# Eight-stage mixed network: retention, PEER experts, attention, feed-forward, recurrent mixer

A Trainium2 kernel in raw Bass, and a series of changes to it. Each change is traced through the code, then its result is given.

The kernel carries 256 tokens of width 1024 in the SBUF tensor `x` through retention, two PEER stages, differential attention, two feed-forward stages, a mixer and a final norm. Python code records instructions in four queues (`PE`, `DV`, `PL`, `AC`). Each `put` stores explicit waits, adds a wait on its predecessor when the queue is chained and not `free`, and returns a token of semaphore and count. Weight tiles stream by DMA through a ring of `NR` slots, matmuls write eight PSUM banks handed out in turn, and `b.free` holds the token that the next user of a bank must wait for. `flow()` is run twice, first to collect the tile list into `plan` and then, with counts and queues cleared, to fill the queues that the engine blocks emit.

## The inputs

The reference program's inputs, by name, type and shape:

~~~text
x: float32 [1, 256, 1024]
ret_w_in: float32 [1, 1024, 6144]
ret_w_out: float32 [1, 2048, 1024]
kv_w: float32 [1024, 2048]
diff_w_q: float32 [1, 1024, 1024]
diff_lambda: float32 [1, 4, 64]
diff_subln_g: float32 [1, 128]
diff_w_out: float32 [1, 1024, 1024]
peer_w_q: float32 [2, 1024, 2048]
peer_subkeys: float32 [2, 8, 2, 128, 128]
peer_u: float32 [2, 16384, 1024]
peer_v: float32 [2, 16384, 1024]
ln_g: float32 [2, 2, 1024]
ln_b: float32 [2, 2, 1024]
ffn1_norm_2: float32 [1, 1024]
ffn1_w1_2: float32 [1, 1024, 2816]
ffn1_w3_2: float32 [1, 1024, 2816]
ffn1_w2_2: float32 [1, 2816, 1024]
mix_norm_2: float32 [1, 1024]
w_in_2: float32 [1, 1024, 5288]
shift_mu_2: float32 [1, 1696]
rwkv_w0_2: float32 [1, 512]
rwkv_w_up_2: float32 [1, 32, 512]
rwkv_a0_2: float32 [1, 512]
rwkv_a_up_2: float32 [1, 32, 512]
rwkv_g_up_2: float32 [1, 96, 512]
rwkv_k_k_2: float32 [1, 512]
rwkv_k_a_2: float32 [1, 512]
rwkv_r_k_2: float32 [1, 8, 64]
rwkv_lnx_g_2: float32 [1, 512]
rwkv_lnx_b_2: float32 [1, 512]
rwkv_proj_2: float32 [1, 512, 1024]
fox_f_bias_2: float32 [1, 8]
fox_q_norm_2: float32 [1, 64]
fox_k_norm_2: float32 [1, 64]
fox_proj_2: float32 [1, 512, 1024]
w_out_2: float32 [1, 1024, 1024]
ffn2_norm_2: float32 [1, 1024]
ffn2_w1_2: float32 [1, 1024, 2816]
ffn2_w3_2: float32 [1, 1024, 2816]
ffn2_w2_2: float32 [1, 2816, 1024]
final_norm_2: float32 [1024]
~~~

## The kernel

This version passes the check below. Parts that the changes do not touch are left out, as marked.

~~~python
import math
from contextlib import ExitStack
import numpy as np
import concourse.bass as bass
from concourse import mybir
F32 = mybir.dt.float32
U32 = mybir.dt.uint32
FR = mybir.dt.float32r
ALU = mybir.AluOpType
ACT = mybir.ActivationFunctionType
AX = mybir.AxisListType.X
T = 256
DM = 1024
UNIT = 1024
NR = 4
NH = 3
ALPHA = 4.0 ** 0.25
LN_EPS = 1e-5
LNX_EPS = 64e-5
RMS_EPS = 1e-6
NEG = -1e30
ACT_ONEHOTS = 3
LAM_INIT = 0.8 - 0.6 * math.exp(-0.3)
COLS = {}
# ... lines 25 to 29 left out
NCOL = _n
CON = {}
# ... lines 32 to 36 left out
NCON = _n
RT = 512 + 512 + 4 * 384
MK = 64 * 9
class Queue:
    def __init__(self, sem, chain):
        self.sem, self.chain = sem, chain
        self.n = 0
        self.ops = []
        self.free = False
    def put(self, fn, waits, sig=True):
        waits = list(waits)
        if self.chain and self.n and not self.free:
            waits.append((self.sem, self.n))
        if sig:
            self.n += 1
        self.ops.append((waits, fn, self.sem if sig else None))
        return (self.sem, self.n)
# ... lines 54 to 63 left out
class Elem(Queue):
    def tt(self, out, a, b, op, *w):
        return self.put(lambda e: e.tensor_tensor(out, a, b, op), w)
    def ts(self, out, a, s1, s2, op0, op1, *w):
        if s2 is None:
            return self.put(lambda e: e.tensor_scalar(out, a, s1, None, op0), w)
        return self.put(lambda e: e.tensor_scalar(out, a, s1, s2, op0, op1), w)
    def stt(self, out, a, s, b, op0, op1, *w):
        return self.put(lambda e: e.scalar_tensor_tensor(out=out, in0=a, scalar=s, in1=b, op0=op0, op1=op1), w)
    def copy(self, out, a, *w):
        return self.put(lambda e: e.tensor_copy(out, a), w)
    def set(self, out, v, *w):
        return self.put(lambda e: e.memset(out, v), w)
    def red(self, out, a, op, *w):
        return self.put(lambda e: e.tensor_reduce(out, a, AX, op), w)
    def recip(self, out, a, *w):
        return self.put(lambda e: e.reciprocal(out, a), w)
    def bn(self, out, a, *w):
        return self.put(lambda e: e.bn_stats(out, a), w)
    def bna(self, out, a, *w):
        return self.put(lambda e: e.bn_aggr(out, a), w)
    def max8(self, out, a, *w):
        return self.put(lambda e: e.max(out, a), w)
    def idx8(self, out, m, a, *w):
        return self.put(lambda e: e.max_index(out, m, a), w)
    def rep8(self, out, m, a, *w):
        return self.put(lambda e: e.match_replace(out, m, a, -3e38), w)
    def scan(self, out, a, b, *w):
        return self.put(lambda e: e.tensor_tensor_scan(out, a, b, 0.0, ALU.mult, ALU.add), w)
class Scalar(Queue):
    def act(self, out, a, f, *w, bias=0.0, scale=1.0, acc=None):
        if acc is None:
            return self.put(lambda e: e.activation(out, a, f, bias=bias, scale=scale), w)
        return self.put(lambda e: e.activation(out, a, f, bias=bias, scale=scale, accum_out=acc), w)
    def copy(self, out, a, *w):
        return self.put(lambda e: e.activation(out, a, ACT.Copy), w)
class Tensor(Queue):
    def mark(self):
        return (self.sem, self.n)
    def mm(self, out, l, r, start, stop, *w, sig=False):
        return self.put(lambda e: e.matmul(out, l, r, start=start, stop=stop), w, sig)
    def tr(self, out, a, ident, *w, sig=False):
        return self.put(lambda e: e.transpose(out, a, ident), w, sig)
class Bank:
    def __init__(self, t):
        self.ap = t[:, :]
        self.free = ()
def b3(ap, shape, at):
    return ap.unsqueeze(at).broadcast_to(shape)
def program(nc, A, out):
    ctx = ExitStack()
    with ctx:
        def sb(name, n):
            return ctx.enter_context(nc.sbuf_tensor(name, [128, n], F32))
        def sem(name):
            return ctx.enter_context(nc.semaphore(name))
        def both(name, n):
            at = -(-nc.sbuf_base // 32) * 32
            t = sb(name, n)
            return t, nc.alloc_sbuf_tensor_at(name + "_r", [128, n], FR, offset=at)
        def sbr(name, n):
            return ctx.enter_context(nc.sbuf_tensor(name, [128, n], FR))
        W, WF = both("W", 32768)
# ... lines 127 to 130 left out
        xt = sb("x", 2048)
        gbt = xTt[:, 0:2048]
        con = sb("con", NCON)
        col = sb("col", NCOL)
        small = sb("small", 128)
        selT = sb("selT", 768)
        nselt = sb("nsel", 256)
        nsel = nselt[:, :]
        oht, ohr = both("oht", 2048)
        xT = xTr[:, :].rearrange("p (c t) -> p c t", c=8)
        x = xt[:, :].rearrange("p (a d) -> p a d", a=2)
        banks = [Bank(ctx.enter_context(nc.psum_tensor(f"ps{i}", [128, 512], F32))) for i in range(8)]
        PE = Tensor(sem("s_pe"), False)
        DV = Elem(sem("s_dve"), True)
        PL = Elem(sem("s_pool"), True)
        AC = Scalar(sem("s_act"), True)
        def C(name, w=None):
            o = CON[name]
            return con[:, o:o + (w or {"ident": 128, "iota": 128, "causal": 256, "dcos": 16, "dsin": 16,
                                       "mhalf": 8, "bdones": 128, "eye2": 64}[name])]
        ident = C("ident")
        def pc(name, i=0, rows=slice(0, 128)):
            return col[rows, COLS[name] + i:COLS[name] + i + 1]
        top = [0]
        def alloc(n, at=None):
            if at is not None:
                top[0] = at
            o = top[0]
            top[0] += n
            assert top[0] <= 32768, top[0]
            return W[:, o:o + n]
        def parts(chunks):
            o = top[0]
            alloc(chunks * 512)
            return WF[:, o:o + chunks * 512].rearrange("p (c t) -> p c t", c=chunks)
        nb = [0]
        pool = [list(range(8))]
        def bank():
            b = banks[pool[0][nb[0] % len(pool[0])]]
            nb[0] += 1
            return b
# ... lines 172 to 183 left out
        end_waits = []
        def load(pairs, *w):
            s = load_sems[nl[0]]
            nl[0] += 1
            for i, (o, a) in enumerate(pairs):
                def go(e, o=o, a=a):
                    e.dma_start(o, a).then_inc(s, 16)
                PL.ops.append((list(w) if i == 0 else [], go, None))
            return (s, 16 * len(pairs))
# ... lines 193 to 199 left out
        def as32(ap):
            return ap.bitcast(F32)
        def arrive(i):
            return (sem_ring[i % NR], 16 * (i // NR + 1))
# ... lines 204 to 242 left out
        def to_parts(src, nchunk, dst, waits, gain=None):
            for c in range(0, nchunk, 2):
                b = bank()
                k = 0
                for j in range(2):
                    for tt in range(2):
                        t = PE.tr(b.ap[:, j * 256 + tt * 128:j * 256 + tt * 128 + 128], src(tt, c + j), ident,
                                  *(list(waits) + list(b.free) if k == 0 else []), sig=k == 3)
                        k += 1
                pv = b.ap.rearrange("p (j t) -> p j t", j=2)
                if gain is None:
                    e = AC.copy(dst[:, c:c + 2, 0:256], pv, t)
                    e = DV.tt(dst[:, c:c + 2, 256:512], pv, as32(dst[:, c:c + 2, 0:256]), ALU.subtract, e)
                else:
                    for j in range(2):
                        e = AC.act(dst[:, c + j, 0:256], pv[:, j, :], ACT.Identity, t, scale=pc(gain, c + j))
                    for j in range(2):
                        e = DV.stt(dst[:, c + j, 256:512], pv[:, j, :], pc(gain, c + j),
                                   as32(dst[:, c + j, 0:256]), ALU.mult, ALU.subtract, e)
                b.free = (e,)
            return [e]
        def mat_t(src, waits):
            n, (h, l), arr = take(src)
            b = bank()
            for k in range(8):
                PE.mm(b.ap, h[:, k * 128:k * 128 + 128], xT[:, k, :], k == 0, False,
                      *((arr, *waits, *b.free) if k == 0 else ()))
                tok = PE.mm(b.ap[:, 0:256], l[:, k * 128:k * 128 + 128], xT[:, k, 0:256], False, k == 7, sig=k == 7)
            used[n] = tok
            return b, tok
        HS = [oht[:, 0:256], oht[:, 256:512]]
# ... lines 274 to 276 left out
        def halves(out, b, tok, *w):
            u = hn[0] % 2
            hn[0] += 1
            t = AC.copy(hs[u], b.ap[:, 256:512], tok, *hs_used[u])
            t = DV.tt(out, b.ap[:, 0:256], hs[u], ALU.add, t, *w)
            hs_used[u] = (t,)
            b.free = (t,)
            return t
# ... lines 285 to 301 left out
        def mat_out(srcs, lhs, waits, prep=None):
            bs = [bank() for _ in range(4)]
            n_ = len(srcs)
            pt = prep(0) if prep else None
            for k, src in enumerate(srcs):
                now, v = pt, lhs(k)
                if prep and k + 1 < n_:
                    pt = prep(k + 1)
                n, (h, l), arr = take(src)
                for tt in range(2):
                    ah, al = v[:, tt * 128:tt * 128 + 128], v[:, 256 + tt * 128:256 + tt * 128 + 128]
                    for nh in range(2):
                        b = bs[tt * 2 + nh]
                        w = ([arr] + ([now] if now else []) if tt + nh == 0 else []) + (
                            (list(waits) if tt + nh == 0 else []) + list(b.free) if k == 0 else [])
                        PE.mm(b.ap, ah, h[:, nh * 512:nh * 512 + 512], k == 0, False, *w)
                        PE.mm(b.ap, ah, l[:, nh * 512:nh * 512 + 512], False, False)
                        tok = PE.mm(b.ap, al, h[:, nh * 512:nh * 512 + 512], False, k == n_ - 1, sig=tt + nh == 2)
                used[n] = tok
                if prep:
                    prep_used[k % 4] = tok
            return bs, tok
# ... lines 324 to 330 left out
        def rsqrt(outp, inp, n, scale, eps, *w):
            t = DV.ts(outp, inp, scale, eps, ALU.mult, ALU.add, *w)
            mh = C("mhalf", 1)
            shp = list(outp.shape)
            return PL.tt(outp, outp, mh.broadcast_to(shp) if len(shp) == 2 else b3(mh, shp, 1), ALU.pow, t)
        def layer_norm(bs, tok, gbtok):
            for tt in range(2):
                for nh in range(2):
                    b = bs[tt * 2 + nh]
                    xv = x[:, tt, nh * 512:nh * 512 + 512]
                    t = DV.stt(xv, xv, ALPHA, b.ap, ALU.mult, ALU.add, tok)
                    b.free = (t,)
                    DV.bn(rs_st[:, tt, nh, :], xv)
                t = DV.bna(rs_mv[:, tt, :], rs_st[:, tt, :, :].rearrange("p h s -> p (h s)"))
            t = rsqrt(rs_r, rs_mv[:, :, 1], 2, 1.0, LN_EPS)
            for tt in range(2):
                DV.ts(x[:, tt, :], x[:, tt, :], rs_mv[:, tt, 0:1], rs_r[:, tt:tt + 1], ALU.subtract, ALU.mult, t)
                DV.tt(x[:, tt, :], x[:, tt, :], gbt[:, 0:1024], ALU.mult, gbtok)
                t = DV.tt(x[:, tt, :], x[:, tt, :], gbt[:, 1024:2048], ALU.add)
            return t
        def rms(xs, xtok):
            for tt in range(2):
                t = AC.act(xs[:, tt, :], x[:, tt, :], ACT.Square, xtok, acc=rs_s[:, tt:tt + 1])
            t = rsqrt(rs_r, rs_s, 2, 1.0 / DM, RMS_EPS, t)
            for tt in range(2):
                t = DV.ts(xs[:, tt, :], x[:, tt, :], rs_r[:, tt:tt + 1], None, ALU.mult, None, t)
            return t
        def gb_load(i, *w):
            return load([(gbt[:, 0:1024], prow(2 * i, 1024)), (gbt[:, 1024:2048], prow(2 * i + 1, 1024))], *w)
        def prow(r, n):
            return A["prow"][r:r + 1, 0:n].broadcast_to([128, n])
        def flow():
# ... lines 363 to 366 left out
            def retention(xtok):
                CS, SC = tabs[:, 0:512], tabs[:, 512:1024]
# ... lines 369 to 379 left out
                for h in range(4):
# ... lines 381 to 389 left out
                    for tt in range(2):
                        vt = AC.copy(v[tt], bs[tt].ap, t)
                        bs[tt].free = (vt,)
                    b = bank()
                    q, k = qk
                    for c in range(2):
# ... lines 396 to 403 left out
                    for tt in range(2):
                        gt = AC.act(sg[tt], bs[tt].ap, ACT.Silu, t, *([ptok] if ptok else []))
                        bs[tt].free = (gt,)
                    ys = [bank(), bank()]
                    PE.mm(ys[0].ap, sT[:, 0:128], v[0], True, True, st_t, vt, *ys[0].free)
                    PE.mm(ys[1].ap, sT[:, 128:256], v[0], True, False, *ys[1].free)
# ... lines 410 to 415 left out
                    for tt in range(2):
                        d = DV.ts(yn[tt], ys[tt].ap, mv[:, tt * 2:tt * 2 + 1], rr[:, tt:tt + 1], ALU.subtract, ALU.mult, r)
                        ys[tt].free = (d,)
                        ptok = DV.tt(yn[tt], yn[tt], sg[tt], ALU.mult, gt)
                    if h == 3:
                        gbtok = gb_load(0, gt)
                    yt = to_parts(lambda tt, c: yn[tt][:, c * 128:c * 128 + 128], 4, ygT[:, h * 4:h * 4 + 4, :], [ptok])
                bs, t = mat_out([A["ret_out"][i] for i in range(16)], lambda k: ygT[:, k, :], yt)
                return layer_norm(bs, t, gbtok)
            xn = retention(xtok)
            def peer_flow(l, xn, gbi):
                xtok = to_parts(lambda tt, c: x[:, tt, c * 128:c * 128 + 128], 8, xT, [xn])
                Wv = W[:, :].rearrange("p (a t) -> p a t", t=256)
                A0 = 69
                qT = alloc(4096, A0 * 256).rearrange("p (c t) -> p c t", c=16)
                sc = [alloc(2048) for _ in range(2)]
                scw = alloc(2048)
                cand = alloc(2048)
                cw = alloc(256)
                s16 = alloc(256)
                i16f = alloc(256)
                topv, ev = alloc(128), alloc(128)
                jf = [alloc(128) for _ in range(2)]
                ssum, rinv = alloc(8), alloc(8)
                picks = [[alloc(128) for _ in range(3)] for _ in range(2)]
                i16u, posu, ju = alloc(256).bitcast(U32), alloc(128).bitcast(U32), alloc(128).bitcast(U32)
                for i in range(16):
# ... lines 443 to 445 left out
                for tt in range(2):
                    for g in range(4):
                        b = bank()
                        for j in range(4):
                            hp = g * 4 + j
                            at = (hp % 8) * 128
                            t = PE.mm(b.ap[:, j * 128:j * 128 + 128], qT[:, hp, tt * 128:tt * 128 + 128],
                                      kt[hp // 8][1][:, at:at + 128], True, True,
                                      *((qt, kt[hp // 8][2], *b.free) if j == 0 else ()), sig=j == 3)
                        e = AC.copy(sc[tt][:, g * 512:g * 512 + 512], b.ap, t)
                        b.free = (e,)
                for i, _, _ in kt:
# ... lines 458 to 461 left out
                late = []
                def u_unit(i):
                    b, t = mat_t(A["peer_u"][l * 128 + i], xtok)
                    t = halves(ut[i % 2], b, t, *utt[i % 2])
                    e = gelu()
                    late.append((i, t))
                    return e
                def gelu():
                    e = None
                    if late:
                        i, t = late.pop()
                        e = AC.act(Wv[:, i, :], ut[i % 2], ACT.Gelu_apprx_tanh, t)
                        utt[i % 2] = (e,)
                    return e
                res = {}
                def topk():
                    for tt in range(2):
                        s = sc[tt].rearrange("p (c n) -> p c n", c=16)
                        sw = scw.rearrange("p (c n) -> p c n", c=16)
                        for c in range(16):
# ... lines 482 to 488 left out
                            yield
                        DV.copy(i16f, i16u)
                        yield
                        sv = s16.rearrange("p (h z n) -> p h z n", h=8, z=2)
# ... lines 493 to 512 left out
                        yield
                        DV.red(ssum, e3, ALU.add, t)
                        DV.recip(rinv, ssum)
                        DV.tt(picks[tt][2].rearrange("p (h k) -> p h k", h=8), e3, b3(rinv, [128, 8, 16], 2), ALU.mult)
                        for z in range(2):
                            if z == 0:
                                DV.ts(ju, posu, 4, None, ALU.logical_shift_right, None)
                            else:
                                DV.ts(ju, posu, 15, None, ALU.bitwise_and, None)
                            DV.copy(jf[z], ju)
                            yield
                            eq = cand.rearrange("p (k j) -> p k j", j=16)
                            DV.tt(eq, b3(jf[z], [128, 128, 16], 2), b3(C("iota")[:, 0:16], [128, 128, 16], 1), ALU.is_equal)
                            yield
                            for h in range(8):
                                eh = eq[:, h * 16:h * 16 + 16, :]
                                DV.tt(eh, eh, b3(iv[:, h, z, :], [128, 16, 16], 1), ALU.mult)
                                if h % 2:
                                    yield
                            d = DV.red(picks[tt][z], eq, ALU.add)
                            yield
                        b = bank()
                        for z in range(3):
                            t = PE.tr(b.ap[:, z * 128:z * 128 + 128], picks[tt][z], ident,
                                      *((d, *b.free) if z == 0 else ()), sig=z == 2)
                        DV.copy(sv3[:, :, tt * 128:tt * 128 + 128],
                                b.ap[:, 0:384].rearrange("p (z t) -> p z t", z=3), t)
                        res["sel"] = DV.ts(nsel[:, tt * 128:tt * 128 + 128], b.ap[:, 0:128], -1.0, None, ALU.mult, None)
                        b.free = (res["sel"],)
                sv3 = selT[:, :].rearrange("p (z t) -> p z t", z=3)
                sub[0] = PL
                steps = topk()
                for i in range(128):
                    for _ in range(1 + i % 2):
                        end = next(steps, "end")
                    assert i < A0 + 24 or end == "end"
                    u_unit(i)
                e = gelu()
                sub[0] = DV
                oh = [z[:, q * 1024:q * 1024 + 1024].rearrange("p (s z n) -> p s z n", s=4, z=2)
                      for z in (oht[:, :], xTt[:, :]) for q in range(2)]
                iota = C("iota")
                selt = res["sel"]
                DV.free = True
                oused = [(e, PE.mark())] * 4
                prods = {}
                for g in range(64 + 2):
                    if g < 64:
                        p = g % 4
                        for s in range(4):
                            tk = g * 4 + s
                            tb = DV.ts(oh[p][:, s, 1, :], iota, sv3[:, 1, tk:tk + 1], sv3[:, 2, tk:tk + 1],
                                       ALU.is_equal, ALU.mult, selt, *oused[p])
                            if s < ACT_ONEHOTS:
                                ta = AC.act(oh[p][:, s, 0, :], iota, ACT.Abs, selt, *oused[p], bias=nsel[:, tk:tk + 1])
                                ta = AC.act(oh[p][:, s, 0, :], oh[p][:, s, 0, :], ACT.Relu, bias=1.0, scale=-1.0)
                            else:
                                tb = DV.ts(oh[p][:, s, 0, :], iota, sv3[:, 0, tk:tk + 1], None, ALU.is_equal, None)
                        b = bank()
                        for s in range(4):
                            t = PE.mm(b.ap[:, s * 128:s * 128 + 128], oh[p][:, s, 1, :], oh[p][:, s, 0, :], True, True,
# ... lines 574 to 581 left out
                gbtok = gb_load(gbi, prods[63][1])
                ohp = ohr[:, :].rearrange("p (s t) -> p s t", s=4)
                prep_used.clear()
                AC.free = True
                def prep(k):
                    v = ohp[:, k % 4, :]
                    t = AC.copy(v[:, 0:256], Wv[:, k, :], gt, *([prep_used[k % 4]] if k >= 4 else [prods[63][1]]))
                    return DV.tt(v[:, 256:512], Wv[:, k, :], as32(v[:, 0:256]), ALU.subtract, t)
                bs, t = mat_out([A["peer_v"][l * 128 + i] for i in range(128)], lambda k: ohp[:, k % 4, :], [gt], prep)
                DV.free = False
                AC.free = False
                return layer_norm(bs, t, gbtok)
            xn = peer_flow(0, xn, 1)
            def softmax(b, kw, mask, s, p, mx, ss, t, *w):
                bv = b.ap.rearrange("p (m k) -> p m k", m=2)[:, :, 0:kw]
                d = DV.tt(s[:, :, 0:kw], bv, b3(mask, [128, 2, kw], 1), ALU.add, t, *w)
                b.free = (d,)
                DV.red(mx, s[:, :, 0:kw], ALU.max)
                d = DV.ts(mx, mx, -0.125, None, ALU.mult, None)
                for m in range(2):
                    a = AC.act(p[:, m, 0:kw], s[:, m, 0:kw], ACT.Exp, d, bias=mx[:, m:m + 1], scale=0.125,
                               acc=ss[:, m:m + 1])
                return a
            def diff(xn, gbi):
                lamt = alloc(256, 0)
                lp = alloc(128)
                ls = alloc(8)
                sub = alloc(128)
                lt = load([(lamt, prow(12, 256)), (sub, prow(11, 128))], xn)
                xtok = to_parts(lambda tt, c: x[:, tt, c * 128:c * 128 + 128], 8, xT, [xn])
                lv = lamt.rearrange("p (a b n) -> p a b n", a=2, b=2)
                DV.tt(lp.rearrange("p (a n) -> p a n", a=2), lv[:, :, 0, :], lv[:, :, 1, :], ALU.mult, lt)
                d = DV.red(ls[:, 0:2], lp.rearrange("p (a n) -> p a n", a=2), ALU.add)
                a = AC.act(ls[:, 2:4], ls[:, 0:2], ACT.Exp, d)
                DV.tt(ls[:, 4:5], ls[:, 3:4], ls[:, 2:3], ALU.subtract, a)
                nlam_t = DV.ts(ls[:, 5:6], ls[:, 4:5], -LAM_INIT, None, ALU.add, None)
                nlam = ls[:, 5:6]
                nat = [alloc(2048).rearrange("p (a d) -> p a d", a=2) for _ in range(3)]
                names = ["diff_q", "kv_k", "kv_v"]
                for z in range(3):
                    for nbk in range(2):
                        bs, t = mat_n([A[names[z]][nbk * 4 + j] for j in range(4)], xtok)
                        for tt in range(2):
                            e = AC.copy(nat[z][:, tt, nbk * 512:nbk * 512 + 512], bs[tt].ap, t)
                            bs[tt].free = (e,)
                    if z == 1:
# ... lines 628 to 649 left out
                def heads(tt, h0, ob):
# ... lines 651 to 656 left out
                    for h in range(h0, h0 + 4):
                        b = bank()
                        t = PE.mm(b.ap[:, 0:kw], qT[0:64, h, tt * 128:tt * 128 + 128], kT[0:64, h, 0:kw], True, True,
                                  *qkt, *b.free, sig=True)
# ... lines 661 to 666 left out
                        DV.tt(ss[:, 3:4], ss[:, 3:4], nlam, ALU.mult)
                        DV.ts(at[:, 0:kw], p[:, 0, 0:kw], ss[:, 2:3], None, ALU.mult, None, *trt)
                        d = DV.stt(at[:, 0:kw], p[:, 1, 0:kw], ss[:, 3:4], at[:, 0:kw], ALU.mult, ALU.add)
                        b = bank()
                        for kb in range(tt + 1):
                            t = PE.tr(b.ap[:, kb * 128:kb * 128 + 128], at[:, kb * 128:kb * 128 + 128], ident,
                                      *((d, *b.free) if kb == 0 else ()), sig=kb == tt)
                        trt = (t,)
                        e = AC.copy(aT[:, 0:kw], b.ap[:, 0:kw], t)
                        b.free = (e,)
                        yield
                        for kb in range(tt + 1):
                            t = PE.mm(ob.ap[:, (h % 4) * 128:(h % 4) * 128 + 128], aT[:, kb * 128:kb * 128 + 128],
                                      nat[2][:, kb, h * 128:h * 128 + 128], kb == 0, kb == tt,
                                      *((e, *(ob.free if h == h0 else ())) if kb == 0 else ()), sig=kb == tt)
                    oc = AC.copy(o[:, tt, h0 * 128:h0 * 128 + 512], ob.ap, t)
                    ob.free = (oc,)
                    octoks.append(oc)
# ... lines 685 to 687 left out
                rr = alloc(16).rearrange("p (a h) -> p a h", a=2)
                for tt in range(2):
                    ov = o[:, tt, :].rearrange("p (h d) -> p h d", h=8)
                    DV.tt(sq[:, tt, :], o[:, tt, :], o[:, tt, :], ALU.mult, oc)
                    DV.red(rr[:, tt, :], sq[:, tt, :].rearrange("p (h d) -> p h d", h=8), ALU.add)
                    t = rsqrt(rr[:, tt, :], rr[:, tt, :], 8, 1.0 / 128, LN_EPS)
                    DV.tt(ov, ov, b3(rr[:, tt, :], [128, 8, 128], 2), ALU.mult, t)
                    t = DV.stt(ov, ov, 1.0 - LAM_INIT, b3(sub, [128, 8, 128], 1), ALU.mult, ALU.mult)
                oT = parts(8)
                tk = to_parts(lambda tt, c: o[:, tt, c * 128:c * 128 + 128], 8, oT, [t])
                bs, t = mat_out([A["diff_out"][i] for i in range(8)], lambda k: oT[:, k, :], tk)
                return layer_norm(bs, t, gbtok)
            xn = diff(xn, 2)
            xn = peer_flow(1, xn, 3)
            def ffn(xn, w13, w2, gain):
                xs = alloc(2048, 0).rearrange("p (a d) -> p a d", a=2)
                hid = parts(22)
                hs[:] = HS
                t1, t2, t3 = ([oht[:, o:o + 256], oht[:, o + 256:o + 512]] for o in (512, 1024, 1536))
                t = rms(xs, xn)
                xtok = to_parts(lambda tt, c: xs[:, tt, c * 128:c * 128 + 128], 8, xT, [t], gain)
                def cut(i, d):
                    a = AC.copy(hid[:, i, 0:256], t2[i % 2], d)
                    return DV.tt(hid[:, i, 256:512], t2[i % 2], as32(hid[:, i, 0:256]), ALU.subtract, a)
                for i in range(22):
                    u = i % 2
                    b, t = mat_t(A[w13][2 * i], xtok)
                    d = halves(t1[u], b, t)
                    if i:
                        cut(i - 1, dm)
                    b, t = mat_t(A[w13][2 * i + 1], xtok)
                    halves(t2[u], b, t)
                    a = AC.act(t3[u], t1[u], ACT.Silu, d)
                    dm = DV.tt(t2[u], t2[u], t3[u], ALU.mult, a)
                d = cut(21, dm)
                bs, t = mat_out([A[w2][i] for i in range(22)], lambda k: hid[:, k, :], [d])
                for tt in range(2):
                    for nh in range(2):
                        b = bs[tt * 2 + nh]
                        xv = x[:, tt, nh * 512:nh * 512 + 512]
                        d = DV.stt(xv, b.ap, 0.5, xv, ALU.mult, ALU.add, t)
                        b.free = (d,)
                return d
            xn = ffn(xn, "f1_13", "f1_2", "ffn1")
            def mixer(xn):
                xs = alloc(2048, 0).rearrange("p (a d) -> p a d", a=2)
                t = rms(xs, xn)
                xtok = to_parts(lambda tt, c: xs[:, tt, c * 128:c * 128 + 128], 8, xT, [t], "mix")
                BD = [alloc(2048, 0 if i == 0 else None).rearrange("p (u n) -> p u n", u=16) for i in range(5)]
                bon, gT, eL = alloc(1024), alloc(1024), alloc(1024)
                base = top[0]
                P = alloc(14 * 256).rearrange("p (c t) -> p c t", c=14)
                U = [alloc(514).rearrange("p (c t) -> p c t", c=2) for _ in range(2)]
                lgd, Lc, eP, eN, av, kk, kn, tmp = (alloc(1024) for _ in range(8))
                dif = tmp[:, 0:512].rearrange("p (c t) -> p c t", c=2)
                upt, gpt = alloc(512), alloc(512)
                rst = eL
                fnat = [alloc(1024).rearrange("p (a d) -> p a d", a=2) for _ in range(2)]
                FOX = 32768 - 3072
                assert top[0] <= FOX
                fnat.append(alloc(1024, FOX).rearrange("p (a d) -> p a d", a=2))
                fqT = alloc(1024).rearrange("p (c t) -> p c t", c=4)
                fkT = alloc(1024).rearrange("p (c t) -> p c t", c=4)
                mkp = eL[:, 0:MK]
                hs[:] = [tmp[:, 512:768], tmp[:, 768:1024]]
                nrm, wf = selT[:, 0:128], selT[:, 128:192]
                fz = [oht[0:8, 1536:1792], oht[0:8, 1792:2048], selT[0:8, 192:448], selT[0:8, 448:704]]
                c4 = lambda z: z.rearrange("p (c t) -> p c t", c=4)
                ldu = load([(upt[0:64, :], A["wup"]), (gpt[0:96, :], A["gup"])])
                fl = load([(nrm[:, 0:64], prow(9, 64)), (nrm[:, 64:128], prow(10, 64)), (wf, A["in_f"])])
                for i in range(5):
                    zt = PL.set(BD[i], 0.0, *xtok)
                for i in range(2):
                    zu = DV.set(U[i][:, :, 0:1], 0.0, *xtok)
                zr = DV.set(rst, 1.0)
                zr = DV.set(rst.rearrange("p (u t) -> p u t", u=16)[:, :, 0:1], 0.0)
                ut = [None, None]
                res = {}
                g4 = lambda z, g: z[:, g * 512:g * 512 + 512]
                un = lambda z, i: z[:, i * 128:i * 128 + 128]
                def rwkv():
# ... lines 769 to 852 left out
                    LT = alloc(2048, base)
                    MT, BT, KT = alloc(2048), alloc(2048), alloc(2048)
                    X, XT = alloc(2048), alloc(2048)
# ... lines 856 to 866 left out
                    def prod(lhs, rhs, g, *w):
                        b = bank()
                        for j in range(4):
                            t = PE.mm(b.ap[:, j * 128:j * 128 + 128], lhs(g * 4 + j), rhs(g * 4 + j), True, True,
                                      *((*w, *b.free) if j == 0 else ()), sig=j == 3)
                        return b, t
# ... lines 873 to 923 left out
                    S = sc_[:, 0:256].rearrange("p (c v) -> p c v", c=4)
                    R = sc_[:, 256:512].rearrange("p (c v) -> p c v", c=4)
                    SA = sc_[:, 512:768].rearrange("p (c v) -> p c v", c=4)
                    Y = sc_[:, 1024:2048]
# ... lines 928 to 1003 left out
                def fox():
# ... lines 1005 to 1052 left out
                    for tt in range(2):
                        kw = 128 * (tt + 1)
                        mask = C("causal")[:, 256 - kw:256]
                        for hp in range(4):
# ... lines 1057 to 1071 left out
                            d = DV.tt(s[:, :, 0:kw], p[:, :, 0:kw], b3(ss[:, 2:4], [128, 2, kw], 2), ALU.mult)
                            b = bank()
                            for m_ in range(2):
                                for kb in range(tt + 1):
                                    t = PE.tr(b.ap[:, m_ * 256 + kb * 128:m_ * 256 + kb * 128 + 128],
                                              s[:, m_, kb * 128:kb * 128 + 128], ident,
                                              *((d, *b.free) if m_ + kb == 0 else ()), sig=m_ == 1 and kb == tt)
                            strd = (t,)
                            e = AC.copy(aT[:, :, 0:kw], b.ap.rearrange("p (m k) -> p m k", m=2)[:, :, 0:kw], t, *pt)
                            b.free = (e,)
                            yield
# ... lines 1083 to 1089 left out
                            pt = (pt,)
                        oc = AC.copy(o[:, tt, :], ob.ap, *pt)
                        ob.free = (oc,)
                        yield
                    res["oc"] = (o, oc)
                weave([(rwkv(), [0, 1, 2, 3]), (fox(), [4, 5, 6])])
                yT, d, yt = res["y"]
                o, oc = res["oc"]
                top[0] = base + 1024
                m = alloc(2048).rearrange("p (a d) -> p a d", a=2)
                gate = alloc(2048).rearrange("p (a d) -> p a d", a=2)
                def gates(name, *w):
                    for nbk in range(2):
                        bs, t = mat_n([A[name][nbk * 4 + j] for j in range(4)], [yt, *xtok])
                        for tt in range(2):
                            e = AC.act(gate[:, tt, nbk * 512:nbk * 512 + 512], bs[tt].ap, ACT.Sigmoid, t, *w)
                            bs[tt].free = (e,)
                    return e
                ge = gates("in_ga", d)
                yP = ohr[:, :].rearrange("p (c t) -> p c t", c=4)
                yv = c4(yT)
                e = AC.copy(yP[:, :, 0:256], yv, d, oc)
                d = DV.tt(yP[:, :, 256:512], yv, as32(yP[:, :, 0:256]), ALU.subtract, e)
                bs, t = mat_out([A["rw_out"][i] for i in range(4)], lambda k: yP[:, k, :], [d])
                for tt in range(2):
                    for nh in range(2):
                        b = bs[tt * 2 + nh]
                        md = DV.tt(m[:, tt, nh * 512:nh * 512 + 512], b.ap, gate[:, tt, nh * 512:nh * 512 + 512], ALU.mult, t, ge)
                        b.free = (md,)
                oT = parts(4)
                assert top[0] <= base + 8192 + 4096
                tk = to_parts(lambda tt, c: o[:, tt, c * 128:c * 128 + 128], 4, oT, [oc])
                ge = gates("in_gb", md)
                bs, t = mat_out([A["fx_out"][i] for i in range(4)], lambda k: oT[:, k, :], tk)
                for tt in range(2):
                    for nh in range(2):
                        b = bs[tt * 2 + nh]
                        gv = gate[:, tt, nh * 512:nh * 512 + 512]
                        mv = m[:, tt, nh * 512:nh * 512 + 512]
                        d = DV.tt(gv, gv, b.ap, ALU.mult, t, ge)
                        b.free = (d,)
                        d = DV.tt(mv, mv, gv, ALU.add)
                top[0] = 0
                mT = parts(8)
                tk = to_parts(lambda tt, c: m[:, tt, c * 128:c * 128 + 128], 8, mT, [d])
                bs, t = mat_out([A["w_out"][i] for i in range(8)], lambda k: mT[:, k, :], tk)
                for tt in range(2):
                    for nh in range(2):
                        b = bs[tt * 2 + nh]
                        xv = x[:, tt, nh * 512:nh * 512 + 512]
                        d = DV.tt(xv, b.ap, xv, ALU.add, t)
                        b.free = (d,)
                return d
            xn = mixer(xn)
            xn = ffn(xn, "f2_13", "f2_2", "ffn2")
            fin = gbt[:, 0:1024]
            ft = load([(fin, prow(8, 1024))], xn)
            xs = alloc(2048, 0).rearrange("p (a d) -> p a d", a=2)
            t = rms(xs, xn)
            for tt in range(2):
                xn = DV.tt(x[:, tt, :], xs[:, tt, :], fin, ALU.mult, ft)
            return xn
        flow()
        plan[:] = tiles
        for q in (PE, DV, PL, AC):
            q.n, q.ops = 0, []
        for b in banks:
            b.free = ()
        for z in (tiles, released, done, used, prep_used):
            z.clear()
        hs[:] = HS
        hs_used[:] = [(), ()]
        for z in (nb, nl, hn):
            z[0] = 0
        xn = flow()
        s_out = sem("s_out")
        block = ctx.enter_context(nc.Block())
        @block.sync
        def _(eng):
            seen = {}
            for i, (src, _) in enumerate(tiles):
# ... lines 1171 to 1175 left out
                eng.dma_start(ring[i % NR][:, :], src).then_inc(sem_ring[i % NR], 16)
            eng.wait_ge(xn[0], xn[1])
            eng.dma_start(out.rearrange("(a p) d -> p a d", p=128), x).then_inc(s_out, 16)
            eng.wait_ge(s_out, 16)
        @block.gpsimd
        def _(eng):
            seen = {}
            for waits, fn, sm_ in PL.ops:
                for s, v in waits:
                    if seen.get(s.name, 0) < v:
                        seen[s.name] = v
                        eng.wait_ge(s, v)
                ins = fn(eng)
                if sm_ is not None:
                    ins.then_inc(sm_, 1)
        @block.scalar
        def _(eng):
            AC.emit(eng)
        @block.vector
        def _(eng):
            DV.emit(eng)
        @block.tensor
        def _(eng):
            PE.emit(eng)
def tiles_t(w):
    n = w.shape[1]
    return w.reshape(8, 128, n // 128, 128).transpose(2, 1, 0, 3).reshape(n // 128, 128, UNIT)
def tiles_n(w):
    n = w.shape[1]
    return w.reshape(4, 2, 128, n // 512, 512).transpose(3, 0, 2, 1, 4).reshape(n // 128, 128, UNIT)
def tiles_o(w):
    return w.reshape(w.shape[0] // 128, 128, UNIT)
def constants():
    f = np.float32
    con = np.zeros((128, NCON), f)
    def put(name, a):
        con[:, CON[name]:CON[name] + a.shape[1]] = a
    p = np.arange(128)
    put("ident", np.eye(128, dtype=f))
    put("iota", np.tile(np.arange(128, dtype=f), (128, 1)))
# ... lines 1216 to 1246 left out
    def lev(row, c, b):
        return same & (row // (2 * b) == c // (2 * b)) & ((row // b) % 2 == 1) & ((c // b) % 2 == 0)
# ... lines 1249 to 1254 left out
def layout(v):
# ... lines 1256 to 1278 left out
    def pc(name, a):
        a = a.reshape(-1, 128).T
        pcol[:, COLS[name]:COLS[name] + a.shape[1]] = a
    pc("ffn1", v["ffn1_norm_2"])
    pc("mix", v["mix_norm_2"])
    pc("ffn2", v["ffn2_norm_2"])
    mu = v["shift_mu_2"][0]
    pc("mu", mu[:1536])
# ... lines 1287 to 1301 left out
    def w13(a, b):
        c = np.stack([a.reshape(1024, 22, 128), b.reshape(1024, 22, 128)], 2).reshape(1024, 5632)
        return tiles_t(c)
    return {
        "con": con, "rtab": rtab, "mtab": mtab, "prow": prow, "pcol": pcol, "x": v["x"][0],
        "ret_qk": np.concatenate(qk), "ret_vg": np.concatenate(vg), "ret_out": tiles_o(v["ret_w_out"][0]),
        "peer_q": np.concatenate([tiles_t(v["peer_w_q"][l]) for l in range(2)]),
# ... lines 1309 to 1311 left out
        "peer_v": np.concatenate([tiles_o(v["peer_v"][l]) for l in range(2)]),
        "kv_k": tiles_n(v["kv_w"][:, :1024]), "kv_v": tiles_n(v["kv_w"][:, 1024:]),
        "diff_q": tiles_n(v["diff_w_q"][0]), "diff_out": tiles_o(v["diff_w_out"][0]),
        "f1_13": w13(v["ffn1_w1_2"][0], v["ffn1_w3_2"][0]), "f1_2": tiles_o(v["ffn1_w2_2"][0]),
        "f2_13": w13(v["ffn2_w1_2"][0], v["ffn2_w3_2"][0]), "f2_2": tiles_o(v["ffn2_w2_2"][0]),
        "in_shift": shift, "in_fox": tiles_n(fox[:, :1536]),
        "in_f": fox[:, 1536:].reshape(8, 128, 8).transpose(1, 0, 2).reshape(128, 64),
        "in_ga": tiles_n(win[:, 3240:4264]), "in_gb": tiles_n(win[:, 4264:5288]),
        "wup": np.concatenate([v["rwkv_w_up_2"][0], v["rwkv_a_up_2"][0]]), "gup": v["rwkv_g_up_2"][0],
        "selr": selr.reshape(8, 2048),
        "rw_out": tiles_o(v["rwkv_proj_2"][0]), "fx_out": tiles_o(v["fox_proj_2"][0]), "w_out": tiles_o(v["w_out_2"][0]),
    }
def kernel(**inputs):
    import concourse.bacc as _bacc
    from concourse.bass_utils import run_bass_kernel_spmd as _run
    arrays = {k: np.ascontiguousarray(a) for k, a in layout({k: np.asarray(a) for k, a in inputs.items()}).items()}
    nc = _bacc.Bacc("TRN2", target_bir_lowering=False, num_devices=1)
    aps = {k: nc.dram_tensor(f"in_{k}", a.shape, mybir.dt.from_np(a.dtype), kind="ExternalInput").ap()
           for k, a in arrays.items()}
    out = nc.dram_tensor("out_0", (T, DM), F32, kind="ExternalOutput").ap()
    program(nc, aps, out)
    r = _run(nc, [{f"in_{k}": a for k, a in arrays.items()}], core_ids=[0])
    return r.results[0]["out_0"].reshape(1, T, DM)
~~~

## The check

Each version is built for the chip and then run in the instruction-level simulator with its race detector on. The run must end, and the outputs must be finite and agree with the reference within bounds. A version can fail by a data race (a PSUM bank conflict among them), a semaphore race, a deadlock, NaN or inf, wrong values, a read of memory that it has not written, or a refusal by the build. The simulator fills memory that was never written with NaN and refuses most reads of bytes that still belong to an earlier tile.

## Change 1, to the kernel above

~~~diff
--- before.py
+++ after.py
@@ -110,7 +110,7 @@
         self.free = ()
 def b3(ap, shape, at):
     return ap.unsqueeze(at).broadcast_to(shape)
-def program(nc, A, out):
+def program(nc, A, out, stop=99):
     ctx = ExitStack()
     with ctx:
         def sb(name, n):
@@ -531,16 +531,15 @@
                                     yield
                             d = DV.red(picks[tt][z], eq, ALU.add)
                             yield
-                        b = bank()
-                        for z in range(3):
-                            t = PE.tr(b.ap[:, z * 128:z * 128 + 128], picks[tt][z], ident,
-                                      *((d, *b.free) if z == 0 else ()), sig=z == 2)
-                        DV.copy(sv3[:, :, tt * 128:tt * 128 + 128],
-                                b.ap[:, 0:384].rearrange("p (z t) -> p z t", z=3), t)
-                        res["sel"] = DV.ts(nsel[:, tt * 128:tt * 128 + 128], b.ap[:, 0:128], -1.0, None, ALU.mult, None)
-                        b.free = (res["sel"],)
+                    b = bank()
+                    for z in range(3):
+                        t = PE.tr(b.ap[:, z * 128:z * 128 + 128], picks[tt][z], ident,
+                                  *((d, *b.free) if z == 0 else ()), sig=z == 2)
+                    DV.copy(sv3[:, :, tt * 128:tt * 128 + 128],
+                            b.ap[:, 0:384].rearrange("p (z t) -> p z t", z=3), t)
+                    res["sel"] = DV.ts(nsel[:, tt * 128:tt * 128 + 128], b.ap[:, 0:128], -1.0, None, ALU.mult, None)
+                    b.free = (res["sel"],)
                 sv3 = selT[:, :].rearrange("p (z t) -> p z t", z=3)
-                sub[0] = PL
                 steps = topk()
                 for i in range(128):
                     for _ in range(1 + i % 2):
@@ -548,7 +547,6 @@
                     assert i < A0 + 24 or end == "end"
                     u_unit(i)
                 e = gelu()
-                sub[0] = DV
                 oh = [z[:, q * 1024:q * 1024 + 1024].rearrange("p (s z n) -> p s z n", s=4, z=2)
                       for z in (oht[:, :], xTt[:, :]) for q in range(2)]
                 iota = C("iota")
@@ -591,7 +589,8 @@
                 DV.free = False
                 AC.free = False
                 return layer_norm(bs, t, gbtok)
-            xn = peer_flow(0, xn, 1)
+            if stop > 1:
+                xn = peer_flow(0, xn, 1)
             def softmax(b, kw, mask, s, p, mx, ss, t, *w):
                 bv = b.ap.rearrange("p (m k) -> p m k", m=2)[:, :, 0:kw]
                 d = DV.tt(s[:, :, 0:kw], bv, b3(mask, [128, 2, kw], 1), ALU.add, t, *w)
@@ -697,8 +696,10 @@
                 tk = to_parts(lambda tt, c: o[:, tt, c * 128:c * 128 + 128], 8, oT, [t])
                 bs, t = mat_out([A["diff_out"][i] for i in range(8)], lambda k: oT[:, k, :], tk)
                 return layer_norm(bs, t, gbtok)
-            xn = diff(xn, 2)
-            xn = peer_flow(1, xn, 3)
+            if stop > 2:
+                xn = diff(xn, 2)
+            if stop > 3:
+                xn = peer_flow(1, xn, 3)
             def ffn(xn, w13, w2, gain):
                 xs = alloc(2048, 0).rearrange("p (a d) -> p a d", a=2)
                 hid = parts(22)
@@ -728,7 +729,8 @@
                         d = DV.stt(xv, b.ap, 0.5, xv, ALU.mult, ALU.add, t)
                         b.free = (d,)
                 return d
-            xn = ffn(xn, "f1_13", "f1_2", "ffn1")
+            if stop > 4:
+                xn = ffn(xn, "f1_13", "f1_2", "ffn1")
             def mixer(xn):
                 xs = alloc(2048, 0).rearrange("p (a d) -> p a d", a=2)
                 t = rms(xs, xn)
@@ -1116,6 +1118,8 @@
                         b = bs[tt * 2 + nh]
                         md = DV.tt(m[:, tt, nh * 512:nh * 512 + 512], b.ap, gate[:, tt, nh * 512:nh * 512 + 512], ALU.mult, t, ge)
                         b.free = (md,)
+                if stop == 6:
+                    return DV.copy(x, m)
                 oT = parts(4)
                 assert top[0] <= base + 8192 + 4096
                 tk = to_parts(lambda tt, c: o[:, tt, c * 128:c * 128 + 128], 4, oT, [oc])
@@ -1129,6 +1133,8 @@
                         d = DV.tt(gv, gv, b.ap, ALU.mult, t, ge)
                         b.free = (d,)
                         d = DV.tt(mv, mv, gv, ALU.add)
+                if stop == 7:
+                    return DV.copy(x, m)
                 top[0] = 0
                 mT = parts(8)
                 tk = to_parts(lambda tt, c: m[:, tt, c * 128:c * 128 + 128], 8, mT, [d])
@@ -1140,14 +1146,17 @@
                         d = DV.tt(xv, b.ap, xv, ALU.add, t)
                         b.free = (d,)
                 return d
-            xn = mixer(xn)
-            xn = ffn(xn, "f2_13", "f2_2", "ffn2")
-            fin = gbt[:, 0:1024]
-            ft = load([(fin, prow(8, 1024))], xn)
-            xs = alloc(2048, 0).rearrange("p (a d) -> p a d", a=2)
-            t = rms(xs, xn)
-            for tt in range(2):
-                xn = DV.tt(x[:, tt, :], xs[:, tt, :], fin, ALU.mult, ft)
+            if stop > 5:
+                xn = mixer(xn)
+            if stop > 8:
+                xn = ffn(xn, "f2_13", "f2_2", "ffn2")
+            if stop > 9:
+                fin = gbt[:, 0:1024]
+                ft = load([(fin, prow(8, 1024))], xn)
+                xs = alloc(2048, 0).rearrange("p (a d) -> p a d", a=2)
+                t = rms(xs, xn)
+                for tt in range(2):
+                    xn = DV.tt(x[:, tt, :], xs[:, tt, :], fin, ALU.mult, ft)
             return xn
         flow()
         plan[:] = tiles
@@ -1321,7 +1330,7 @@
         "selr": selr.reshape(8, 2048),
         "rw_out": tiles_o(v["rwkv_proj_2"][0]), "fx_out": tiles_o(v["fox_proj_2"][0]), "w_out": tiles_o(v["w_out_2"][0]),
     }
-def kernel(**inputs):
+def kernel(stop=99, **inputs):
     import concourse.bacc as _bacc
     from concourse.bass_utils import run_bass_kernel_spmd as _run
     arrays = {k: np.ascontiguousarray(a) for k, a in layout({k: np.asarray(a) for k, a in inputs.items()}).items()}
@@ -1329,6 +1338,6 @@
     aps = {k: nc.dram_tensor(f"in_{k}", a.shape, mybir.dt.from_np(a.dtype), kind="ExternalInput").ap()
            for k, a in arrays.items()}
     out = nc.dram_tensor("out_0", (T, DM), F32, kind="ExternalOutput").ap()
-    program(nc, aps, out)
+    program(nc, aps, out, stop)
     r = _run(nc, [{f"in_{k}": a for k, a in arrays.items()}], core_ids=[0])
     return r.results[0]["out_0"].reshape(1, T, DM)
~~~

The change adds a `stop` argument that can skip later stages, drops the switch of `sub[0]` to `PL` around the `u_unit` loop, and dedents the `picks` transposes out of `topk`'s `tt` loop. Two things are to be checked: whether both 128-token halves of `selT` and `nsel` are written before the one-hots read them, and whether work issued through `sub[0]` stays correctly ordered on `DV`.

After the dedent, the lines from `b = bank()` to `b.free = (res["sel"],)` stand level with `for tt in range(2):` inside `topk`. They run once, when that loop has ended with `tt` equal to 1. The one `DV.copy` fills tokens 128 to 255 of each `sv3` plane, and the one write to `nsel[:, tt * 128:tt * 128 + 128]` fills columns 128 to 255.

`selt = res["sel"]` is satisfied by that write alone. Group 0, slot 0 gives `tk` 0, and its `s` of 0 is under `ACT_ONEHOTS`, so ScalarE takes `bias=nsel[:, tk:tk + 1]` from column 0. In the first `peer_flow` the trip that wrote columns 0 to 127 no longer exists. ScalarE reads bytes never written, and the first 32 groups do so for 96 columns.

The VectorE one-hots miss tokens 0 to 127 of `sv3` too, under the same waits. `selT` is scratch shared with other stages, while the printed lines write `nsel` nowhere else, so its columns 0 to 127 are empty in the first `peer_flow`. `sub[0]` only selects a queue, and `put` returns that queue's own token; it cannot fill those columns.

Verdict: it reads memory that it has not written, or goes out of bounds.

Result: the version read memory that it had not written, or went out of bounds.

~~~text
RuntimeError: Attempt to read data for sbuf tensor nsel (id: 25) accessed memory that's uninitialized
~~~

## Change 2, to the kernel above

This one passes the check and is taken as given; later changes start from it.

~~~diff
--- before.py
+++ after.py
@@ -110,7 +110,7 @@
         self.free = ()
 def b3(ap, shape, at):
     return ap.unsqueeze(at).broadcast_to(shape)
-def program(nc, A, out):
+def program(nc, A, out, stop=99):
     ctx = ExitStack()
     with ctx:
         def sb(name, n):
@@ -540,7 +540,6 @@
                         res["sel"] = DV.ts(nsel[:, tt * 128:tt * 128 + 128], b.ap[:, 0:128], -1.0, None, ALU.mult, None)
                         b.free = (res["sel"],)
                 sv3 = selT[:, :].rearrange("p (z t) -> p z t", z=3)
-                sub[0] = PL
                 steps = topk()
                 for i in range(128):
                     for _ in range(1 + i % 2):
@@ -548,7 +547,6 @@
                     assert i < A0 + 24 or end == "end"
                     u_unit(i)
                 e = gelu()
-                sub[0] = DV
                 oh = [z[:, q * 1024:q * 1024 + 1024].rearrange("p (s z n) -> p s z n", s=4, z=2)
                       for z in (oht[:, :], xTt[:, :]) for q in range(2)]
                 iota = C("iota")
@@ -591,7 +589,8 @@
                 DV.free = False
                 AC.free = False
                 return layer_norm(bs, t, gbtok)
-            xn = peer_flow(0, xn, 1)
+            if stop > 1:
+                xn = peer_flow(0, xn, 1)
             def softmax(b, kw, mask, s, p, mx, ss, t, *w):
                 bv = b.ap.rearrange("p (m k) -> p m k", m=2)[:, :, 0:kw]
                 d = DV.tt(s[:, :, 0:kw], bv, b3(mask, [128, 2, kw], 1), ALU.add, t, *w)
@@ -1116,6 +1115,8 @@
                         b = bs[tt * 2 + nh]
                         md = DV.tt(m[:, tt, nh * 512:nh * 512 + 512], b.ap, gate[:, tt, nh * 512:nh * 512 + 512], ALU.mult, t, ge)
                         b.free = (md,)
+                if stop == 6:
+                    return DV.copy(x, m)
                 oT = parts(4)
                 assert top[0] <= base + 8192 + 4096
                 tk = to_parts(lambda tt, c: o[:, tt, c * 128:c * 128 + 128], 4, oT, [oc])
@@ -1129,6 +1130,8 @@
                         d = DV.tt(gv, gv, b.ap, ALU.mult, t, ge)
                         b.free = (d,)
                         d = DV.tt(mv, mv, gv, ALU.add)
+                if stop == 7:
+                    return DV.copy(x, m)
                 top[0] = 0
                 mT = parts(8)
                 tk = to_parts(lambda tt, c: m[:, tt, c * 128:c * 128 + 128], 8, mT, [d])
@@ -1140,14 +1143,17 @@
                         d = DV.tt(xv, b.ap, xv, ALU.add, t)
                         b.free = (d,)
                 return d
-            xn = mixer(xn)
-            xn = ffn(xn, "f2_13", "f2_2", "ffn2")
-            fin = gbt[:, 0:1024]
-            ft = load([(fin, prow(8, 1024))], xn)
-            xs = alloc(2048, 0).rearrange("p (a d) -> p a d", a=2)
-            t = rms(xs, xn)
-            for tt in range(2):
-                xn = DV.tt(x[:, tt, :], xs[:, tt, :], fin, ALU.mult, ft)
+            if stop > 5:
+                xn = mixer(xn)
+            if stop > 8:
+                xn = ffn(xn, "f2_13", "f2_2", "ffn2")
+            if stop > 9:
+                fin = gbt[:, 0:1024]
+                ft = load([(fin, prow(8, 1024))], xn)
+                xs = alloc(2048, 0).rearrange("p (a d) -> p a d", a=2)
+                t = rms(xs, xn)
+                for tt in range(2):
+                    xn = DV.tt(x[:, tt, :], xs[:, tt, :], fin, ALU.mult, ft)
             return xn
         flow()
         plan[:] = tiles
@@ -1321,7 +1327,7 @@
         "selr": selr.reshape(8, 2048),
         "rw_out": tiles_o(v["rwkv_proj_2"][0]), "fx_out": tiles_o(v["fox_proj_2"][0]), "w_out": tiles_o(v["w_out_2"][0]),
     }
-def kernel(**inputs):
+def kernel(stop=99, **inputs):
     import concourse.bacc as _bacc
     from concourse.bass_utils import run_bass_kernel_spmd as _run
     arrays = {k: np.ascontiguousarray(a) for k, a in layout({k: np.asarray(a) for k, a in inputs.items()}).items()}
@@ -1329,6 +1335,6 @@
     aps = {k: nc.dram_tensor(f"in_{k}", a.shape, mybir.dt.from_np(a.dtype), kind="ExternalInput").ap()
            for k, a in arrays.items()}
     out = nc.dram_tensor("out_0", (T, DM), F32, kind="ExternalOutput").ap()
-    program(nc, aps, out)
+    program(nc, aps, out, stop)
     r = _run(nc, [{f"in_{k}": a for k, a in arrays.items()}], core_ids=[0])
     return r.results[0]["out_0"].reshape(1, T, DM)
~~~

## Change 3, on top of change 2

~~~diff
--- before.py
+++ after.py
@@ -426,7 +426,7 @@
             def peer_flow(l, xn, gbi):
                 xtok = to_parts(lambda tt, c: x[:, tt, c * 128:c * 128 + 128], 8, xT, [xn])
                 Wv = W[:, :].rearrange("p (a t) -> p a t", t=256)
-                A0 = 69
+                A0 = 64
                 qT = alloc(4096, A0 * 256).rearrange("p (c t) -> p c t", c=16)
                 sc = [alloc(2048) for _ in range(2)]
                 scw = alloc(2048)
@@ -529,28 +529,30 @@
                                 DV.tt(eh, eh, b3(iv[:, h, z, :], [128, 16, 16], 1), ALU.mult)
                                 if h % 2:
                                     yield
-                            d = DV.red(picks[tt][z], eq, ALU.add)
+                            res["topk"] = DV.red(picks[tt][z], eq, ALU.add)
                             yield
-                        b = bank()
-                        for z in range(3):
-                            t = PE.tr(b.ap[:, z * 128:z * 128 + 128], picks[tt][z], ident,
-                                      *((d, *b.free) if z == 0 else ()), sig=z == 2)
-                        DV.copy(sv3[:, :, tt * 128:tt * 128 + 128],
-                                b.ap[:, 0:384].rearrange("p (z t) -> p z t", z=3), t)
-                        res["sel"] = DV.ts(nsel[:, tt * 128:tt * 128 + 128], b.ap[:, 0:128], -1.0, None, ALU.mult, None)
-                        b.free = (res["sel"],)
+                steps = topk()
+                for i in range(64):
+                    for _ in range(3):
+                        next(steps, None)
+                    u_unit(i)
+                assert next(steps, "end") == "end"
                 sv3 = selT[:, :].rearrange("p (z t) -> p z t", z=3)
-                steps = topk()
-                for i in range(128):
-                    for _ in range(1 + i % 2):
-                        end = next(steps, "end")
-                    assert i < A0 + 24 or end == "end"
+                for tt in range(2):
+                    b = bank()
+                    for z in range(3):
+                        t = PE.tr(b.ap[:, z * 128:z * 128 + 128], picks[tt][z], ident,
+                                  *((res["topk"], *b.free) if z == 0 else ()), sig=z == 2)
+                    DV.copy(sv3[:, :, tt * 128:tt * 128 + 128],
+                            b.ap[:, 0:384].rearrange("p (z t) -> p z t", z=3), t)
+                    selt = DV.ts(nsel[:, tt * 128:tt * 128 + 128], b.ap[:, 0:128], -1.0, None, ALU.mult, None)
+                    b.free = (selt,)
+                for i in range(64, 128):
                     u_unit(i)
                 e = gelu()
                 oh = [z[:, q * 1024:q * 1024 + 1024].rearrange("p (s z n) -> p s z n", s=4, z=2)
                       for z in (oht[:, :], xTt[:, :]) for q in range(2)]
                 iota = C("iota")
-                selt = res["sel"]
                 DV.free = True
                 oused = [(e, PE.mark())] * 4
                 prods = {}
@@ -696,8 +698,10 @@
                 tk = to_parts(lambda tt, c: o[:, tt, c * 128:c * 128 + 128], 8, oT, [t])
                 bs, t = mat_out([A["diff_out"][i] for i in range(8)], lambda k: oT[:, k, :], tk)
                 return layer_norm(bs, t, gbtok)
-            xn = diff(xn, 2)
-            xn = peer_flow(1, xn, 3)
+            if stop > 2:
+                xn = diff(xn, 2)
+            if stop > 3:
+                xn = peer_flow(1, xn, 3)
             def ffn(xn, w13, w2, gain):
                 xs = alloc(2048, 0).rearrange("p (a d) -> p a d", a=2)
                 hid = parts(22)
@@ -1115,8 +1119,6 @@
                         b = bs[tt * 2 + nh]
                         md = DV.tt(m[:, tt, nh * 512:nh * 512 + 512], b.ap, gate[:, tt, nh * 512:nh * 512 + 512], ALU.mult, t, ge)
                         b.free = (md,)
-                if stop == 6:
-                    return DV.copy(x, m)
                 oT = parts(4)
                 assert top[0] <= base + 8192 + 4096
                 tk = to_parts(lambda tt, c: o[:, tt, c * 128:c * 128 + 128], 4, oT, [oc])
~~~

The change lowers `A0` to 64, runs all of `topk` within the first 64 `u_unit` calls, moves the `picks` transposes after them, and adjusts the `stop` guards. Two things are to be checked: whether every `gelu` write to `Wv` from index 64 on follows the last read of the scratch there, and whether `res["topk"]` and `selt` cover both halves of `picks`, `selT` and `nsel`.

`A0 * 256` is 16384, so scratch starts at `Wv` slot 64. `u_unit(i)` calls `gelu` before its own `late.append((i, t))`, so it issues the write of slot i-1; the first loop writes slots 0 to 62. That loop makes 192 `next` calls. The version it starts from asserts an end by i=93, after 141 calls, and the moved block held no `yield`, so `topk` is exhausted. `qT` was read by matmuls that `AC.copy` into `sc` awaited. The last scratch readers are the `picks` transposes. `DV.copy` waits on the third, and the Trainium skill, page "TensorE: Matmul & The Clock Gate", has matmuls complete in program order. Slot 64 is written in `u_unit(65)`, waiting on a `halves` count later than `selt` on chained `DV`. Every later slot waits on a still higher count.

`res["topk"]` is rebound by four reductions and ends on `tt` 1, `z` 1, the last `DV` operation of `topk`. The chain makes its count cover all six `picks`. The new `tt` loop fills tokens 0 to 127 and 128 to 255, and `selt` is the second write, whose count includes the first.

Verdict: it passes the check.

Result: the version passed the check.

## Change 4, on top of change 2

~~~diff
--- before.py
+++ after.py
@@ -540,6 +540,7 @@
                         res["sel"] = DV.ts(nsel[:, tt * 128:tt * 128 + 128], b.ap[:, 0:128], -1.0, None, ALU.mult, None)
                         b.free = (res["sel"],)
                 sv3 = selT[:, :].rearrange("p (z t) -> p z t", z=3)
+                sub[0] = PL
                 steps = topk()
                 for i in range(128):
                     for _ in range(1 + i % 2):
@@ -547,6 +548,7 @@
                     assert i < A0 + 24 or end == "end"
                     u_unit(i)
                 e = gelu()
+                sub[0] = DV
                 oh = [z[:, q * 1024:q * 1024 + 1024].rearrange("p (s z n) -> p s z n", s=4, z=2)
                       for z in (oht[:, :], xTt[:, :]) for q in range(2)]
                 iota = C("iota")
@@ -696,8 +698,10 @@
                 tk = to_parts(lambda tt, c: o[:, tt, c * 128:c * 128 + 128], 8, oT, [t])
                 bs, t = mat_out([A["diff_out"][i] for i in range(8)], lambda k: oT[:, k, :], tk)
                 return layer_norm(bs, t, gbtok)
-            xn = diff(xn, 2)
-            xn = peer_flow(1, xn, 3)
+            if stop > 2:
+                xn = diff(xn, 2)
+            if stop > 3:
+                xn = peer_flow(1, xn, 3)
             def ffn(xn, w13, w2, gain):
                 xs = alloc(2048, 0).rearrange("p (a d) -> p a d", a=2)
                 hid = parts(22)
@@ -727,7 +731,8 @@
                         d = DV.stt(xv, b.ap, 0.5, xv, ALU.mult, ALU.add, t)
                         b.free = (d,)
                 return d
-            xn = ffn(xn, "f1_13", "f1_2", "ffn1")
+            if stop > 4:
+                xn = ffn(xn, "f1_13", "f1_2", "ffn1")
             def mixer(xn):
                 xs = alloc(2048, 0).rearrange("p (a d) -> p a d", a=2)
                 t = rms(xs, xn)
@@ -1115,8 +1120,6 @@
                         b = bs[tt * 2 + nh]
                         md = DV.tt(m[:, tt, nh * 512:nh * 512 + 512], b.ap, gate[:, tt, nh * 512:nh * 512 + 512], ALU.mult, t, ge)
                         b.free = (md,)
-                if stop == 6:
-                    return DV.copy(x, m)
                 oT = parts(4)
                 assert top[0] <= base + 8192 + 4096
                 tk = to_parts(lambda tt, c: o[:, tt, c * 128:c * 128 + 128], 4, oT, [oc])
~~~

The change switches `sub[0]` to `PL` before the `u_unit` loop and back to `DV` after it, guards `diff`, the second `peer_flow` and the first `ffn` with `stop`, and drops one early return. Two things are to be checked: whether work issued through `sub[0]` on `PL` is waited for by its readers on other engines, and whether the default `stop` still runs every stage.

`PL = Elem(sem("s_pool"), True)` is chained. A `put` through `sub[0]` on it returns an `s_pool` count, and the gpsimd block prints both sides: `eng.wait_ge(s, v)` for each wait whose count `seen` does not already hold, and `ins.then_inc(sm_, 1)` on the instruction. `load` appends to `PL.ops` with `None` and leaves `PL.n` alone, so `s_pool` counts only `put` operations. The Trainium skill, page "GPSIMD Engine Reference", says consecutive Pool instructions are no barrier between the Q7 cores; the chain supplies that wait. In `u_unit` the PSUM reads are issued by name, `AC.copy(hs[u], b.ap[:, 256:512], tok, *hs_used[u])` and the `DV.tt` after it, so the switch sends none of them to Pool. `mat_t` puts `arr`, the token from `take`, on its first matmul. After `sub[0] = DV`, tokens already handed out still name `s_pool`.

The guards compare 99 with 1, 2, 3, 4, 5, 8 and 9, and all are true. The one remaining early return tests for 7. Every stage runs in both `flow()` calls, and each passes its `xn` to the next.

Verdict: it passes the check.

Result: the version passed the check.
